# A change to a kernel

A Trainium2 kernel in Tile for eight cores. Each change is traced through the code before it is run; then its result is given, and at the end why.

## The inputs

From the reference program:

~~~python
D_MODEL = 1024
BATCH = 1
SEQ = 1024
DEPTH = 2
CTX_LEN = 256
GRID_W = 64
EPS = 1e-6
FOURIER_GROUPS = 4
FOURIER_GD = 64
FOURIER_W = FOURIER_GROUPS * FOURIER_GD
ATT_HEADS = 8
ATT_KV_HEADS = 2
ATT_GROUP = ATT_HEADS // ATT_KV_HEADS
HEAD_DIM = 64
ATT_W = ATT_HEADS * HEAD_DIM
ATT_KV_W = ATT_KV_HEADS * HEAD_DIM
HG_HEADS = 4
HG_DK = 64
HG_DV = 64
HG_W = HG_HEADS * HG_DK
MIX_W = FOURIER_W + ATT_W + HG_W
OFF_FOURIER = 0
OFF_Q = OFF_FOURIER + FOURIER_W
OFF_K = OFF_Q + ATT_W
OFF_V = OFF_K + ATT_KV_W
OFF_FF = OFF_V + ATT_KV_W
OFF_FB = OFF_FF + HG_W
OFF_I = OFF_FB + HG_W
OFF_HQ = OFF_I + HG_W
OFF_G = OFF_HQ + HG_W
PROJ_W = OFF_G + HG_W
D_FF = -(-8 * D_MODEL // (3 * 256)) * 256
ROPE_THETA = 10000.0
Q_BLOCK = 128
HG_CHUNK = 64
kernel_name = "hybrid_fourier_gqa_hgrn2_dit_prefix"
_drawn_inputs = setup_float32
def setup_float32(seed: int = 0) -> dict:
    key = jax.random.key(0)
    ks = jax.random.split(key, 18)
    nrm = jax.random.normal
    f32 = jnp.float32
    return {
        "x": nrm(ks[0], (BATCH, SEQ, D_MODEL), f32),
        "c": nrm(ks[1], (BATCH, D_MODEL), f32),
        "ctx": nrm(ks[2], (BATCH, CTX_LEN, D_MODEL), f32),
        "c_ctx": nrm(ks[3], (D_MODEL,), f32),
        "w_ada": nrm(ks[4], (DEPTH, D_MODEL, 6 * D_MODEL), f32) * D_MODEL ** -0.5,
        "b_ada": nrm(ks[5], (DEPTH, 6 * D_MODEL), f32) * 0.02,
        "w_in": nrm(ks[6], (DEPTH, D_MODEL, PROJ_W), f32) * D_MODEL ** -0.5,
        "w_four": nrm(ks[7], (DEPTH, FOURIER_W, FOURIER_W), f32) * FOURIER_W ** -0.5,
        "q_norm": 1.0 + 0.02 * nrm(ks[8], (DEPTH, HEAD_DIM), f32),
        "k_norm": 1.0 + 0.02 * nrm(ks[9], (DEPTH, HEAD_DIM), f32),
        "hg_lb_logits": 0.5 * nrm(ks[10], (2, DEPTH, HG_W), f32),
        "hg_norm": 1.0 + 0.02 * nrm(ks[11], (DEPTH, HG_DV), f32),
        "w_out": nrm(ks[12], (DEPTH, MIX_W, D_MODEL), f32) * MIX_W ** -0.5,
        "w_gate": nrm(ks[13], (DEPTH, D_MODEL, D_FF), f32) * D_MODEL ** -0.5,
        "w_up": nrm(ks[14], (DEPTH, D_MODEL, D_FF), f32) * D_MODEL ** -0.5,
        "w_down": nrm(ks[15], (DEPTH, D_FF, D_MODEL), f32) * D_FF ** -0.5,
        "final_norm": 1.0 + 0.02 * nrm(ks[16], (D_MODEL,), f32),
    }
def setup_float32(seed=0):
    import zlib
    import numpy as np
    out = dict(_drawn_inputs(seed))
    spreads = {}
    factors = {'ctx': 3.187, 'q_norm': 8.0, 'k_norm': 8.0, 'hg_norm': 8.0, 'final_norm': 2.841}
    for name, (base, spread) in spreads.items():
        noise = np.random.default_rng([zlib.crc32(name.encode()), seed]).standard_normal(out[name].shape)
        drawn = base * np.exp(spread * noise) if base else spread * noise
        out[name] = __import__('jax').numpy.asarray(drawn.astype(out[name].dtype))
    for name, factor in factors.items():
        out[name] = (out[name] * factor).astype(out[name].dtype)
    return out
def setup_inputs():
    return {k: jnp.asarray(v).astype(jnp.bfloat16) for k, v in setup_float32(0).items()}
~~~

## The kernel

This version passes the check below. Parts that the changes do not touch are left out, as marked.

~~~python
import contextlib
import numpy as np
import ml_dtypes
import concourse.bass as bass
from concourse import mybir
AF = mybir.ActivationFunctionType
ALU = mybir.AluOpType
AX = mybir.AxisListType
BF = mybir.dt.bfloat16
F16 = mybir.dt.float16
F32 = mybir.dt.float32
PSUM = bass.MemoryType.PSUM
# ... lines 13 to 16 left out
NX, NC_, T = 128, 32, 160
# ... lines 18 to 52 left out
def _fourier():
# ... lines 54 to 56 left out
    wa = []
    for half in range(2):
        fo = (32 * half + np.arange(32))[None, None, None, :]
        ang = 2 * np.pi * (f * fo / 64.0 + a * d / 8.0)
        wa.append(np.stack([np.cos(ang), -np.sin(ang)], 3).reshape(64, 8, 512))
    def second(n):
        nb = n // 8
# ... lines 64 to 90 left out
    st = contextlib.ExitStack()
    with st:
        _body(tc, nc, ins, outs, st)
def _body(tc, nc, ins, outs, st):
    pers = st.enter_context(tc.tile_pool(name="pers", bufs=1))
    work = st.enter_context(tc.tile_pool(name="work", bufs=1))
    small = st.enter_context(tc.tile_pool(name="small", bufs=2))
    arena = st.enter_context(tc.tile_pool(name="arena", bufs=1))
    wring = st.enter_context(tc.tile_pool(name="wring", bufs=WBUFS))
    sm = st.enter_context(tc.tile_pool(name="sm", bufs=8, space=PSUM))
    V, S, P, PE, SY = nc.vector, nc.scalar, nc.gpsimd, nc.tensor, nc.sync
    S.preload_act_table_set("natural_log_exp_and_others")
    bf_np, f16_np = ml_dtypes.bfloat16, np.float16
    def const(name, arr, dt, np_dt, eng=None):
        d = nc.inline_tensor(np.ascontiguousarray(arr.astype(np_dt)), name=name)
        t = pers.tile(list(arr.shape), dt, name=name + "_s")
        (eng or SY).dma_start(out=t[:], in_=d[:])
        return t
    def at(off, shape, dt, name):
        return arena.tile(shape, dt, name=name, tag=name, offset=off)
    x_in = at(40960, [128, 1024], BF, "x_in")
    c_in = at(43008, [32, 1024], BF, "c_in")
    SY.dma_start(out=x_in[:], in_=ins["x"][0])
    identb = const("identb", np.eye(128), BF, bf_np, S)
    crow = pers.tile([2, 128], BF, name="crow")
    SY.dma_start(out=crow[0:1, :], in_=ins["c"][:])
    S.dma_start(out=crow[1:2, :], in_=ins["c_ctx"][:].unsqueeze(0))
    SY.dma_start(out=c_in[:], in_=ins["ctx"][0])
    rows = pers.tile([102, 128], BF, name="rows")
    for i, nm in ((96, "q_norm"), (98, "k_norm"), (100, "hg_norm")):
        S.dma_start(out=rows[i:i + 2, :].rearrange("a (b f) -> a b f", b=2), in_=ins[nm][:].unsqueeze(1).broadcast_to([2, 2, 64]))
# ... lines 122 to 125 left out
    def wtile(src, after=None):
        w = wring.tile([128, 8, 256], BF, name="wt", tag="w")
        if after is not None:
            P.tensor_copy(w[0:1, 0, 0:1], after)
        return wfill(w, src)
    def ada_w(l, part, after=None):
        w = wring.tile([128, 2048], BF, name="wa_t", tag="w")
        if after is not None:
            P.tensor_copy(w[0:1, 0:1], after)
# ... lines 135 to 137 left out
    def in_w(l, after=None):
# ... lines 139 to 142 left out
    rot = const("rot", rot_np, F16, f16_np, P)
    pid = P.partition_id()
    rope_d = nc.inline_tensor(np.ascontiguousarray(rope_np.astype(f16_np)), name="rope")
    rope = pers.tile([128, 2, T], F16, name="rope_s")
    for i in range(2):
        P.dma_start(out=rope[:, i, :], in_=rope_d[bass.ds(pid, 1), i].rearrange("o p t -> (o p) t"))
    onesd = pers.tile([128, 128], BF, name="onesd")
    V.memset(onesd[:], 1.0 / 1024)
    ones64 = pers.tile([128, 128], BF, name="ones64")
    V.memset(ones64[:], 0.0)
    V.memset(ones64[0:64, 0:64], 1.0 / 64)
# ... lines 154 to 159 stand in the diff
    tpx = [sm.tile([128, 4, 128], BF, name=f"tpx{i}", tag="sm") for i in range(2)]
    tpc = sm.tile([128, 8, 32], BF, name="tpc", tag="sm")
    tpc_ = sm.tile([128, 2], BF, name="tpcc", tag="sm")
    tp = sm.tile([128, 102], BF, name="tp", tag="sm")
    cv = small.tile([128, 2], F32, name="cv", bufs=1)
    ec = small.tile([128, 2], F32, name="ec", bufs=1)
    with tc.manual_schedule(engines={mybir.EngineType.PE}):
        PE.transpose(tpc_[:], crow[:], identb[0:2, 0:2])
        V.tensor_copy(cv[:], tpc_[:])
        S.activation(ec[:], cv[:], AF.Exp, scale=-1.0)
        S.activation(ec[:], ec[:], AF.Ln, bias=1.0)
        S.activation(ec[:], ec[:], AF.Exp, scale=-1.0)
        V.tensor_mul(sc[:], ec[:], cv[:])
        for a in range(2):
            for k in range(4 * a, 4 * a + 4):
                PE.transpose(tpx[a][:, k % 4, :], x_in[:, 128 * k:128 * k + 128], identb[:])
            V.tensor_copy(xT[:, 4 * a:4 * a + 4, 0:NX], tpx[a][:])
# ... lines 177 to 182 stand in the diff
        with tc.collective(replica_groups=G, shared_outs=[o], sems=1) as cc:
            (r,) = cc.sems
            inc = cc.remote_dma_broadcast_einops(o, i, remote_sem=r, repeat=pat)
            cc.wait_inc(r, inc, acquire=[o])
    def alltoall(o, i):
        with tc.collective(replica_groups=G, shared_outs=[o], sems=1) as cc:
            (r,) = cc.sems
            inc = cc.remote_dma_broadcast_einops(o, i, remote_sem=r, rearrange="R P S F -> S P R F")
            cc.wait_inc(r, inc, acquire=[o])
    def ada_part(aws, dt, name):
        ap = sm.tile([128, 16 * len(aws), 2], F32, name="ap", tag="sm")
        for j, w in enumerate(aws):
            for b in range(16):
                PE.matmul(ap[:, 16 * j + b, :], w[:, 128 * b:128 * b + 128], sc[:], start=True, stop=True)
# ... lines 197 to 205 stand in the diff
            V.tensor_reduce(o, rv[:, :, 2 * at_:2 * at_ + 2 * nb].rearrange("p r (a b) -> p a b r", b=2), axis=AX.X, op=ALU.add)
            V.tensor_add(o, o, sv[:, BA + 48 * l + b0:BA + 48 * l + b0 + nb].unsqueeze(2).broadcast_to([128, nb, 2]))
            for which, lo in ((0, 8), (1, 32)):
                if b0 <= lo < b0 + nb:
                    V.tensor_scalar(sc1[l][:, which], mods[l][:, lo:lo + 8, :], 1.0, None, ALU.add)
            at_ += nb
    with tc.manual_schedule(engines={mybir.EngineType.PE}):
        snd0 = ada_part([aw], F32, "adas0")
# ... lines 214 to 220 stand in the diff
    V.memset(rows2[:], 0.0)
    identh = const("identh", np.eye(128), F16, f16_np, SY)
    lb = pers.tile([128, 4], F32, name="lb")
    def late_rows_load(after):
        P.tensor_copy(rows2[0:8, 0:1], after)
# ... lines 226 to 228 left out
    def late_rows():
        tp2 = sm.tile([128, 16], BF, name="tp2", tag="sm")
        PE.transpose(tp2[:], rows2[:], identb[0:16, 0:16])
        V.tensor_copy(sv[:, 102:112], tp2[:, 0:10])
        dl = small.tile([128, 1], F32, name="dl")
        V.tensor_sub(dl[:], sv[:, LBR:LBR + 1], sv[:, LBR + 1:LBR + 2])
        S.activation(dl[:], dl[:], AF.Exp)
# ... lines 236 to 251 stand in the diff
        mf = _decay_sums()
        consts["mf"] = const("mfc", mf, F16, f16_np)
        consts["mb"] = const("mbc", mf[::-1, :, ::-1], F16, f16_np)
# ... lines 255 to 266 stand in the diff
    def sumsq(d, n, ss):
        sq = small.tile([128, 2, T], BF, name="sq")
        S.activation(sq[:, :, 0:n], xT[:, d:d + 2, 0:n], AF.Square)
        for i in range(2):
            PE.matmul(ss[:, 0:n], onesd[:], sq[:, i, 0:n], start=(d + i == 0), stop=(d + i == 7))
    xcs = {}
    def scale_ctx(l, which, d):
        if (l, which) == (1, 1):
            return
        if d == 0:
            xcs[l, which] = work.tile([128, 8, NC_], F32, name="xc")
        P.tensor_mul(xcs[l, which][:, d:d + 2, :], xT[:, d:d + 2, NX:T], sc1[l][:, which, d:d + 2, 1:2].broadcast_to([128, 2, NC_]))
    def norm_mod(l, which, n, ss):
        r = small.tile([128, T], F32, name="rstd")
        xr = work.tile([128, 8, T], F16, name="xr", tag="xr")
        h = work.tile([128, 8, T], F16, name="h")
        sh = 0 if which == 0 else 24
        first = l == 0 and which == 0
        if n > NX:
            xc = work.tile([128, 8, NC_], F32, name="xc") if first else xcs[l, which]
        rsqrt(r[:, 0:n], ss[:, 0:n])
        if n > NX:
            for a, b in ((0, 4), (4, 8)):
                o = xc[:, a:b, :]
                if first:
                    P.tensor_mul(o, xT[:, a:b, NX:T], r[:, NX:T].unsqueeze(1).broadcast_to([128, b - a, NC_]))
                    P.tensor_mul(o, o, sc1[l][:, which, a:b, 1:2].broadcast_to([128, b - a, NC_]))
                else:
                    P.tensor_mul(o, o, r[:, NX:T].unsqueeze(1).broadcast_to([128, b - a, NC_]))
                P.tensor_add(h[:, a:b, NX:T], o, mods[l][:, sh + a:sh + b, 1:2].broadcast_to([128, b - a, NC_]))
        if first:
            for a, b in ((0, 4), (4, 8)):
                V.tensor_mul(xr[:, a:b, 0:NX], xT[:, a:b, 0:NX], r[:, 0:NX].unsqueeze(1).broadcast_to([128, b - a, NX]))
        for k in range(8):
            sk, hk = sc1[l][:, which, k, 0:1], mods[l][:, sh + k, 0:1]
            if first:
                if k % 2:
                    V.tensor_scalar(h[:, k, 0:NX], xr[:, k, 0:NX], sk, hk, ALU.mult, ALU.add)
                else:
                    S.activation(h[:, k, 0:NX], xr[:, k, 0:NX], AF.Identity, bias=hk, scale=sk)
            else:
                V.scalar_tensor_tensor(xr[:, k, 0:NX], xT[:, k, 0:NX], sk, r[:, 0:NX], ALU.mult, ALU.mult)
                if k % 2:
                    V.tensor_scalar(h[:, k, 0:NX], xr[:, k, 0:NX], hk, None, ALU.add)
# ... lines 311 to 320 left out
    def layer(l, wt, ss):
# ... lines 322 to 336 left out
        recv1 = at(0, [128, 8, 2, T], F16, "recv1")
        recv = at(5120, [128, 8, 3, T], F16, "recv")
# ... lines 339 to 354 left out
        def rotate(a, b):
            rp = sm.tile([128, 512], F32, name="rp", tag="sm")
            rv = rp[:, 0:160 * (b - a)].rearrange("p (a t) -> p a t", t=T)
# ... lines 358 to 367 left out
        with tc.manual_schedule(engines={mybir.EngineType.PE}):
# ... lines 369 to 395 left out
            dup(slice(64, 128), 0, proj_u(5), T)
            dup(slice(0, 64), 1, proj_u(7, n2), n2)
            dup(slice(0, 64), 2, proj_u(0, n2), n2)
            ps8 = proj(8, n2)
        flat = lambda ap: ap.rearrange("p r s t -> p r (s t)")
        with tc.collective(replica_groups=G, shared_outs=[flat(recv1[:]), flat(recv[:])], sems=2) as cc:
            incs = [cc.remote_dma_broadcast_einops(flat(o[:]), flat(i_[:]), remote_sem=cc.sems[q], rearrange="R P S F -> S P R F")
                    for q, (o, i_) in enumerate(((recv1, send1), (recv, send)))]
            for q, o in enumerate((recv1, recv)):
                cc.wait_inc(cc.sems[q], incs[q], acquire=[flat(o[:])])
        gv = ps8[:, :, 0:n2]
        S.activation(ge[:, :, 0:n2], gv, AF.Exp, scale=-1.0)
        S.activation(ge[:, :, 0:n2], ge[:, :, 0:n2], AF.Ln, bias=1.0)
        S.activation(ge[:, :, 0:n2], ge[:, :, 0:n2], AF.Exp, scale=-1.0)
        V.scalar_tensor_tensor(sg[:, :, 0:n2], ge[:, :, 0:n2], sv[:, HN + l:HN + l + 1], gv, ALU.mult, ALU.mult)
        def place_g():
            for b in range(2):
                for q in range(4):
                    P.tensor_copy(gt[96:128, 4 * b + q, 0:n2], sg[32 * q:32 * q + 32, b, 0:n2])
        if l == 0:
            mixer_consts()
        w4 = work.tile([128, 2, 256], BF, name="w4")
# ... lines 418 to 420 left out
        if l == 0:
            late_rows_load(recv1[0:8, 0, 0, 0:1])
            aw1 = [ada_w(l_, p_, recv[0:1, 0, 0, 0:1]) for l_, p_ in ((0, 1), (0, 2), (1, 0), (1, 1), (1, 2))]
        P.tensor_copy(wo[0:1, 0, 0:1], recv[0:1, 0, 0, 0:1])
        P.tensor_copy(wo[96:97, 0, 0:1], recv[96:97, 0, 0, 0:1])
        SY.dma_start(out=wo[0:64], in_=ins["w_out"][l][256:768].rearrange("(r p) n -> p r n", p=64))
        SY.dma_start(out=wo[96:128], in_=ins["w_out"][l][768:1024].rearrange("(r p) n -> p r n", p=32))
        mfc, mbc, masks, wa, c2x, c2c = (consts[k] for k in ("mf", "mb", "masks", "wa", "c2x", "c2c"))
        r8 = lambda ap: ap.rearrange("p (r t) -> p r t", r=8)
        cx = slice(1024, 1280)
        xk = lambda ap: ap.rearrange("p (r t) -> p r t", t=128)
        def augment():
            V.tensor_copy(xk(kaug[0:64, 0:1024]), recv1[0:64, :, 1, 0:NX])
            V.tensor_copy(xk(qaug[0:64, 0:1024]), recv1[0:64, :, 0, 0:NX])
            V.tensor_copy(r8(kaug[0:64, cx]), recv1[0:64, :, 1, NX:T])
            if l == 0:
# ... lines 437 to 453 stand in the diff
        kk = at(15360, [128, 1280], F16, "kk")
        qi = at(17920, [128, 1280], F16, "qi")
        ki = at(20480, [128, 1280], F16, "ki")
        nlt = at(23040, [128, 10, 128], F16, "nlt")
        kt = at(25600, [128, 10, 128], F16, "kt")
        def gslice(g):
            g0, g1 = GR[g]
            return g0, g1, 128 * (g1 - g0), slice(128 * g0, 128 * g1)
# ... lines 462 to 471 stand in the diff
            vw = (lambda ap: ap.rearrange("p (r t) -> p r t", t=128)) if g < 2 else r8
            zc = small.tile([128, 512], F16, name="zc")
# ... lines 474 to 496 stand in the diff
            tpl = sm.tile([128, 4, 128], F16, name="tpl", tag="sm")
            for c in range(g1 - g0):
                PE.transpose(tpl[:, c, :], nlh[:, 128 * c:128 * c + 128], identh[:])
            S.copy(nlt[:, g0:g1, :], tpl[:, 0:g1 - g0, :])
        vt = work.tile([128, 10, 32], F16, name="vt")
        def values():
            V.tensor_copy(r8(ev[96:128, 1]), recv[96:128, :, 1, NX:T])
            V.tensor_copy(r8(ev[64:128, 0]), recv[64:128, :, 2, NX:T])
            tpi = sm.tile([128, 10, 32], F16, name="tpi", tag="sm")
            for c in range(10):
                PE.transpose(tpi[:, c, :], recv[96:128, c, 1, 0:NX] if c < 8 else ev[96:128, 1, 128 * (c - 8):128 * (c - 7)], identh[96:128, 96:128])
            S.copy(vt[:], tpi[:])
            tpv = sm.tile([128, 10, 64], F16, name="tpv", tag="sm")
            for c in range(10):
                PE.transpose(tpv[:, c, :], recv[64:128, c, 2, 0:NX] if c < 8 else ev[64:128, 0, 128 * (c - 8):128 * (c - 7)], identh[64:128, 64:128])
            S.copy(vaug[:, :, 0:64], tpv[:])
        dec = work.tile([128, 10], F32, name="dec")
        c4 = lambda ap: ap.rearrange("p (c t) -> p c t", t=128)
        def inter(g):
            g0, g1, n, gs = gslice(g)
            eb = small.tile([128, 4, 2, 128], BF, name="eb")
            for c0 in range(g0, g1, 2):
                bg = sm.tile([128, 2, 2, 128], F32, name="bgi", tag="sm")
                for c in (c0, c0 + 1):
                    PE.matmul(bg[0:64, c - c0], nlt[:, c, 0:64], mfc[:, 6:8, :], start=True, stop=True)
                    PE.matmul(bg[64:128, c - c0], nlt[:, c, 64:128], mbc[:, 6:8, :], start=True, stop=True)
                S.activation(eb[:, c0 - g0:c0 - g0 + 2], bg[:], AF.Exp, scale=-1.0)
# ... lines 524 to 531 stand in the diff
            for c in range(g0, g1):
# ... lines 533 to 553 stand in the diff
            V.tensor_reduce(mn[:, r0:r1], mx[:, r0:r1, :], axis=AX.X, op=ALU.max, negate=True)
            rm = sm.tile([128, 4, 128], F32, name="rm", tag="sm")
            for r in range(r0, r1):
                PE.matmul(rm[64:65, r - r0, :], mn[:, r:r + 1], identb[:], start=True, stop=True)
            S.copy(xk(qaug[64:65, 128 * r0:128 * r1]), rm[64:65, 0:r1 - r0, :])
        def max_ctx():
            for r in range(2):
                sc_ = sm.tile([128, 256], F32, name="scx", tag="sm")
                PE.matmul(sc_[:], qaug[0:64, 1024 + 128 * r:1152 + 128 * r], kaug[0:64, cx], start=True, stop=True)
                V.reduce_max(mx[:, 8 + r, 0:1], sc_[:], axis=AX.X)
            V.tensor_copy(mx[:, 8:10, 1:3], mx[:, 8:10, 0:1].broadcast_to([128, 2, 2]))
        ovs = {}
        pts = {}
        def scores(hf, j):
            bg = sm.tile([128, 512], F32, name="bgs", tag="sm")
            PE.matmul(bg[:], kaug[:, 128 * j:128 * j + 128], qaug[:, 512 * hf:512 * hf + 512], start=True, stop=True)
            pt = arena.tile([128, 512], F16, name="pt", tag="pt", bufs=8, offset=40448)
            S.activation(pt[:], bg[:], AF.Exp)
            pts[hf, j] = pt
        def mix_v(hf, j):
            if j == 0:
                ovs[hf] = sm.tile([128, 512], F32, name="ov", tag="sm")
            PE.matmul(ovs[hf][:], vaug[:, j, :], pts[hf, j][:], start=(j == 0), stop=(j == 9), skip_group_check=True)
        def attend_out(hf):
            ov = ovs[hf]
            rc = work.tile([64, 512], F32, name="rc")
            S.activation(rc[:], ov[64:128], AF.Ln)
            S.activation(rc[:], rc[:], AF.Exp, scale=-1.0)
            V.tensor_mul(send2[0:64, 4 * hf:4 * hf + 4, 0:NX], ov[0:64].rearrange("p (r t) -> p r t", t=NX), rc[:].rearrange("p (r t) -> p r t", t=NX))
        def attend_ctx():
            ptc = work.tile([128, 2, 256], F16, name="ptc", tag="s3")
            for j in range(2):
                sc_ = sm.tile([128, 256], F32, name="scx", tag="sm")
                PE.matmul(sc_[:], kaug[:, 1024 + 128 * j:1152 + 128 * j], qaug[:, cx], start=True, stop=True)
                S.activation(ptc[:, j, :], sc_[:], AF.Exp)
            oc = sm.tile([128, 256], F32, name="ovc", tag="sm")
            for j in range(2):
                PE.matmul(oc[:], vaug[:, 8 + j, :], ptc[:, j, :], start=(j == 0), stop=(j == 1))
            rc = work.tile([64, 256], F32, name="rcc")
            S.activation(rc[:], oc[64:128, :], AF.Ln)
# ... lines 594 to 599 stand in the diff
            p = g % 2
            ee = at(32256 + 3072 * p, [128, 6, 256], BF, f"ee{p}")
            for c in (c0, c0 + 1):
                bg = sm.tile([128, 512], F32, name="bgd", tag="sm")
                PE.matmul(bg[0:64, :], nlt[:, c, 0:64], mfc[:, 0:4, :], start=True, stop=True)
                PE.matmul(bg[64:128, :], nlt[:, c, 64:128], mbc[:, 0:4, :], start=True, stop=True)
                o = slice(128 * (c - c0), 128 * (c - c0) + 128)
                S.activation(ee[:, 0:4, o], bg[:].rearrange("p (a t) -> p a t", a=4), AF.Exp, scale=-1.0)
            bg = sm.tile([128, 2, 2, 128], F32, name="bge", tag="sm")
            for c in (c0, c0 + 1):
# ... lines 610 to 615 stand in the diff
            V.tensor_mul(qb[:], ee[:, 0, :], hqc[:, gs])
            V.tensor_mul(kb[:], ee[:, 5, :], kk[:, gs])
            for i, w in enumerate((8, 16, 32, 64)):
                for lo, half in ((0, 1), (64, 0)):
                    vw = lambda ap: ap.rearrange("p (b h w) -> p b h w", h=2, w=w)[:, :, half, :]
                    V.tensor_mul(vw(qlev[lo:lo + 64, i, 256 * p:256 * p + 256]), vw(ee[lo:lo + 64, 1 + i, :]), vw(hqc[lo:lo + 64, gs]))
                P.tensor_mul(klev[:, i, :], ee[:, 1 + i, :], kk[:, gs])
            scaled[g] = (qb, kb, klev, qlev[:, :, 256 * p:256 * p + 256])
        abs_ = {}
        def chunk_a(c):
            qb, kb, klev, ql = scaled[c // 2]
            cs = slice(128 * (c % 2), 128 * (c % 2) + 128)
            ab = sm.tile([128, 4, 128], F32, name="ab", tag="sm")
            bb = sm.tile([128, 4, 128], F32, name="bb", tag="sm")
            PE.matmul(ab[:, 0, :], kb[0:64, cs], qb[0:64, cs], start=True, stop=True)
            for i in range(3):
                PE.matmul(ab[:, 1 + i, :], klev[:, i, cs], ql[:, i, cs], start=True, stop=True)
            PE.matmul(bb[:, 0, :], kb[64:128, cs], qb[64:128, cs], start=True, stop=True)
            PE.matmul(bb[:, 1, :], klev[:, 3, cs], ql[:, 3, cs], start=True, stop=True)
            am = small.tile([128, 6, 128], BF, name="am", bufs=3)
            V.tensor_mul(am[:, 0:4, :], ab[:], masks[:, 0:4, :])
            V.tensor_mul(am[:, 4:6, :], bb[:, 0:2, :], masks[:, 4:6, :])
            abs_[c] = (bb, am)
# ... lines 639 to 645 stand in the diff
                S.copy(send2[96:128, c, 0:NX], os)
            else:
                S.copy(send2[96:128, 4 * (c - 8):4 * (c - 8) + 4, NX:T], os.rearrange("p (r t) -> p r t", r=4))
        yys = {}
        def fourier_a(ctx):
# ... lines 651 to 659 stand in the diff
            for dh in range(2):
# ... lines 661 to 667 stand in the diff
            w4t = work.tile([128, 2, 256], BF, name="w4t")
            for jt in range(2):
                tpw = sm.tile([128, 256], BF, name="tpw", tag="sm")
                for ft in range(2):
                    PE.transpose(tpw[:, 128 * ft:128 * ft + 128], w4[:, ft, 128 * jt:128 * jt + 128], identb[:])
                S.copy(w4t[:, jt, :], tpw[:])
            w4o = wring.tile([128, 2, 1024], BF, name="w4o", tag="w")
            for ft in range(2):
                for hf in range(2):
                    ps4 = sm.tile([128, 512], F32, name="ps4", tag="sm")
                    for jt in range(2):
                        PE.matmul(ps4[:], w4t[:, jt, 128 * ft:128 * ft + 128], wof[:, jt, 512 * hf:512 * hf + 512], start=(jt == 0), stop=(jt == 1))
                    S.copy(w4o[:, ft, 512 * hf:512 * hf + 512], ps4[:])
            for q in range(4):
                SY.dma_start(out=wo[64:96].rearrange("p (a q) n -> p a q n", q=4)[:, :, q, :], in_=w4o[32 * q:32 * q + 32, :, :])
        recv2 = work.tile([128, 8, T], F16, name="recv2")
        tk = slice(0, n2)
        with tc.manual_schedule(engines={mybir.EngineType.PE, mybir.EngineType.DVE}):
            fold()
            augment()
            row_max(0)
# ... lines 689 to 752 stand in the diff
        osq = work.tile([128, 8, T], BF, name="osq", tag="s2")
        hr = work.tile([128, 4, T], F16, name="hr")
        hrf = work.tile([128, 4, T], F32, name="hrf", tag="s1")
        for a in (0, 2):
            ssb = sm.tile([128, 2, 256], F32, name="ssb", tag="sm")
            S.activation(osq[hs, 2 * a:2 * a + 4, 0:n2], recv2[hs, 2 * a:2 * a + 4, 0:n2], AF.Square)
            V.tensor_mul(recv2[hs, 2 * a:2 * a + 4, 0:n2], recv2[hs, 2 * a:2 * a + 4, 0:n2], gt[hs, 2 * a:2 * a + 4, 0:n2])
# ... lines 760 to 763 left out
            S.activation(hr[hs, a:a + 2, 0:n2], hrf[hs, a:a + 2, 0:n2], AF.Exp, scale=-0.5)
            hv4 = recv2[hs, 2 * a:2 * a + 4, 0:n2].rearrange("p (h i) t -> p h i t", i=2)
            V.tensor_mul(hv4, hv4, hr[hs, a:a + 2, 0:n2].unsqueeze(2).broadcast_to([32, 2, 2, n2]))
        def residual(ps, d, gi):
            V.scalar_tensor_tensor(xT[:, d, 0:NX], ps[:, 0:NX], mods[l][:, gi + d, 0:1], xT[:, d, 0:NX], ALU.mult, ALU.add)
            if n2 > NX:
                V.scalar_tensor_tensor(xT[:, d, NX:T], ps[:, NX:T], mods[l][:, gi + d, 1:2], xT[:, d, NX:T], ALU.mult, ALU.add)
        ss = sm.tile([128, T], F32, name="ss", tag="sm")
        for d in range(8):
            if d % 2 == 0:
                po = sm.tile([128, 2, 256], F32, name="po", tag="sm")
            for r in range(8):
                PE.matmul(po[:, d % 2, 0:n2], wo[:, r, 128 * d:128 * d + 128], recv2[:, r, 0:n2], start=(r == 0), stop=(r == 7))
# ... lines 777 to 782 left out
        aa = at(40960, [128, 22, T], BF, "aa")
        slots = [0]
        def fslot(shape):
            i = slots[0] % (WBUFS + EXTRA)
            slots[0] += 1
            if i < WBUFS:
                return wring.tile(shape, BF, name="fw", tag="w")
            w = arena.tile(shape, BF, name=f"fx{i}", tag=f"fx{i}_{len(shape)}_{shape[1]}", offset=4096 * (i - WBUFS))
            if slots[0] <= WBUFS + EXTRA:
                P.tensor_copy(w[0:1, 0, 0:1], recv2[0:1, 0, 0:1])
# ... lines 793 to 796 left out
            gu = [sm.tile([128, 2, 256], F32, name=f"gu{i}", tag="sm") for i in range(2)]
# ... lines 798 to 808 left out
        dn = [sm.tile([128, 2, 256], F32, name=f"dn{i}", tag="sm") for i in range(4)]
# ... lines 810 to 817 left out
        ss = sm.tile([128, T], F32, name="ss", tag="sm")
# ... lines 819 to 830 left out
    ss = sm.tile([128, T], F32, name="ss", tag="sm")
    for k in range(0, 8, 2):
        sumsq(k, T, ss)
    win1, ss = layer(0, win0, ss)
    _, ss = layer(1, win1, ss)
# ... lines 836 to 847 left out
    with tc.collective(replica_groups=G, shared_outs=[y[:] for y in yg], sems=4) as cc:
        incs = [cc.remote_dma_broadcast_einops(yg[q][:], yo[:, 256 * q:256 * q + 256], remote_sem=cc.sems[q], repeat="R P F -> S P R F")
# ... lines 850 to 854 left out
~~~

## The check

Each version is built for the chip and then run in the instruction-level simulator with its race detector on. The run must end, and the outputs must be finite and agree with the reference within bounds. A version can fail by a data race, a semaphore race, a deadlock, NaN or inf, wrong values, a read of memory that it has not written, or a refusal by the build. The simulator fills memory that was never written with NaN and refuses most reads of bytes that still belong to an earlier tile. Tile gives a tile its slot at its first write; tiles of one tag take their slots in the order in which the code first writes them, while other ready work may be reordered; a deadlock over slots is found when the kernel is built.

## Change 1, to the kernel above

~~~diff
--- before.py
+++ after.py
@@ -154,6 +154,14 @@
     V.memset(ones64[64:128, 64:128], 1.0 / 64)
     epst = pers.tile([128, 1], F32, name="epst")
     V.memset(epst[:], EPS)
+    kaug = pers.tile([128, 1280], F16, name="kaug")
+    qaug = pers.tile([128, 1280], F16, name="qaug")
+    qlev = pers.tile([128, 4, 512], BF, name="qlev")
+    vaug = pers.tile([128, 10, 128], F16, name="vaug")
+    wa = pers.tile([128, 8, 512], F16, name="wa_s")
+    V.memset(kaug[64:128, :], 0.0)
+    V.memset(kaug[64:65, :], 1.0)
+    V.memset(qaug[64:128, :], 0.0)
     sv = pers.tile([128, 120], F32, name="sv")
     sc = pers.tile([128, 2], F16, name="sc")
     xT = pers.tile([128, 8, T], F32, name="xT")
@@ -177,6 +185,9 @@
         for k in range(8):
             PE.transpose(tpc[:, k, :], c_in[:, 128 * k:128 * k + 128], identb[0:32, 0:32])
         S.copy(xT[:, :, NX:T], tpc[:])
+    V.memset(wa[64:128], 0.0)
+    P.memset(qlev[:], 0.0)
+    P.memset(vaug[:, :, 64:128], 1.0)
     mods = [pers.tile([128, 48, 2], F32, name=f"mods{i}") for i in range(2)]
     sc1 = [pers.tile([128, 2, 8, 2], F32, name=f"sc1{i}") for i in range(2)]
     def allgather(o, i, pat):
@@ -197,9 +208,9 @@
         snd = pers.tile([128, 16 * len(aws), 2], dt, name=name)
         S.copy(snd[:], ap[:])
         return snd
-    def ada_share(snd, rv, outs_):
-        n = snd.shape[1]
+    def ada_share(snd, rv):
         allgather(rv[:], snd[:].rearrange("p a b -> p (a b)"), "R P F -> S P R F")
+    def ada_mods(rv, outs_):
         at_ = 0
         for l, b0, nb in outs_:
             o = mods[l][:, b0:b0 + nb, :]
@@ -214,7 +225,8 @@
         PE.transpose(tp[:], rows[:], identb[0:102, 0:102])
     V.tensor_copy(sv[:, 0:102], tp[:])
     rv0 = pers.tile([128, 8, 32], F32, name="rv0")
-    ada_share(snd0, rv0, [(0, 0, 16)])
+    ada_share(snd0, rv0)
+    ada_mods(rv0, [(0, 0, 16)])
     win0 = in_w(0, snd0[0:1, 0, 0:1])
     V.tensor_scalar(sv[:, QN:QN + 2], sv[:, QN:QN + 2], 0.125, None, ALU.mult)
     rows2 = pers.tile([16, 128], BF, name="rows2")
@@ -236,16 +248,7 @@
         V.tensor_scalar(dl[:], dl[:], 1.0, None, ALU.add)
         V.reciprocal(lb[:, 0:1], dl[:])
         V.tensor_scalar(lb[:, 1:2], lb[:, 0:1], -1.0, 1.0, ALU.mult, ALU.add)
-    kaug = pers.tile([128, 1280], F16, name="kaug")
-    V.memset(kaug[64:128, :], 0.0)
-    V.memset(kaug[64:65, :], 1.0)
-    qaug = pers.tile([128, 1280], F16, name="qaug")
-    V.memset(qaug[64:128, :], 0.0)
     send2 = pers.tile([128, 8, T], F16, name="send2")
-    qlev = pers.tile([128, 4, 512], BF, name="qlev")
-    V.memset(qlev[:], 0.0)
-    vaug = pers.tile([128, 10, 128], F16, name="vaug")
-    V.memset(vaug[:, :, 64:128], 1.0)
     wo = pers.tile([128, 8, 1024], BF, name="wo")
     consts = {}
     def mixer_consts():
@@ -255,12 +258,10 @@
         consts["masks"] = const("masks", _masks(), BF, bf_np)
         wa_np, c2x_np, c2c_np = _fourier()
         wa_d = nc.inline_tensor(np.ascontiguousarray(wa_np.astype(f16_np)), name="wa")
-        wa = pers.tile([128, 8, 512], F16, name="wa_s")
-        V.memset(wa[64:128], 0.0)
         P.dma_start(out=wa[0:64], in_=wa_d[bass.ds(pid % 2, 1)].rearrange("o p a f -> (o p) a f"))
         consts["wa"] = wa
         consts["c2x"] = const("c2x", c2x_np, F16, f16_np)
-        consts["c2c"] = const("c2c", c2c_np, F16, f16_np)
+        consts["c2c"] = const("c2c", np.tile(c2c_np, (4, 1, 1, 1)), F16, f16_np)
     def rsqrt(o, i):
         S.activation(o, i, AF.Ln, bias=epst[0:128, :] if o.shape[0] == 128 else epst[96:128, :])
         S.activation(o, o, AF.Exp, scale=-0.5)
@@ -437,17 +438,21 @@
                 V.tensor_copy(r8(qaug[0:64, cx]), recv1[0:64, :, 0, NX:T])
         ev = work.tile([128, 2, 256], F16, name="ev", tag="s3")
         mx = work.tile([128, 10, 3], F32, name="mx")
-        def row_max(r):
-            for hf in range(2):
-                pr = slice(64 * hf, 64 * hf + 64)
-                bg = sm.tile([128, 512], F32, name="bgm", tag="sm")
-                PE.matmul(bg[:].rearrange("p (r t) -> p r t", r=4), recv1[pr, r, 0, 0:NX],
-                          recv1[pr, 4 * hf:4 * hf + 4, 1, 0:NX], start=True, stop=True)
-                V.reduce_max(mx[:, r, hf:hf + 1], bg[:], axis=AX.X)
+        def rmx(r, hf):
+            pr = slice(64 * hf, 64 * hf + 64)
+            bg = sm.tile([128, 512], F32, name="bgm", tag="sm")
+            PE.matmul(bg[:].rearrange("p (r t) -> p r t", r=4), recv1[pr, r, 0, 0:NX],
+                      recv1[pr, 4 * hf:4 * hf + 4, 1, 0:NX], start=True, stop=True)
+            V.reduce_max(mx[:, r, hf:hf + 1], bg[:], axis=AX.X)
+        def rmc(r):
             pr = slice(64 * (r % 2), 64 * (r % 2) + 64)
             sc_ = sm.tile([128, 256], F32, name="scx", tag="sm")
             PE.matmul(r8(sc_[:]), recv1[pr, r, 0, 0:NX], recv1[pr, :, 1, NX:T], start=True, stop=True)
             V.reduce_max(mx[:, r, 2:3], sc_[:], axis=AX.X)
+        def row_max(r):
+            rmx(r, 0)
+            rmx(r, 1)
+            rmc(r)
         tok = (slice(0, NX), slice(NX, T))
         GR = ((0, 4), (4, 8), (8, 10))
         hqc = at(12800, [128, 1280], F16, "hqc")
@@ -462,10 +467,13 @@
         nls = {}
         ers = {}
         def gates_k(g):
+            g0, g1, n, gs = gslice(g)
             if l == 0:
-                g0, g1, n, gs = gslice(g)
                 ew, er = ers[g]
                 (V if g == 0 else P).tensor_mul(kk[:, gs], ew[:, 0:n], er[:, 0:n])
+            else:
+                ew, er, nl = ers[g]
+                V.scalar_tensor_tensor(kk[:, gs], ew[:, 0:n], lb[:, 1:2], nl[:, 0:n], ALU.mult, ALU.mult)
         def gates(g):
             g0, g1, n, gs = gslice(g)
             src = (lambda s_: recv[:, g0:g1, s_, tok[0]]) if g < 2 else (lambda s_: recv[:, :, s_, tok[1]])
@@ -474,23 +482,27 @@
             V.tensor_scalar(vw(zc[:, 0:n]), src(0), -20.0, None, ALU.max)
             ew = arena.tile([128, 512], F32, name="ew", tag="ew", bufs=3, offset=40448)
             S.activation(ew[:, 0:n], zc[:, 0:n], AF.Exp, scale=-1.0)
-            nlh = small.tile([128, 512], F16, name="nlh", bufs=3)
-            er = small.tile([128, 512], BF, name="er", bufs=3) if l == 0 else small.tile([128, 512], F32, name="er1", bufs=1)
+            nlh = nls[g] = small.tile([128, 512], F16, name="nlh", bufs=3)
             if l == 0:
+                er = small.tile([128, 512], BF, name="er", bufs=3)
                 S.activation(nlh[:, 0:n], ew[:, 0:n], AF.Ln, bias=1.0)
                 S.activation(er[:, 0:n], nlh[:, 0:n], AF.Exp, scale=-1.0)
                 ers[g] = (ew, er)
             else:
-                nl = small.tile([128, 512], F32, name="nl", bufs=1)
+                nl = at(28160 + 2048 * g, [128, 512], F32, f"nl{g}")
+                er = at(34304 + 2048 * g, [128, 512], F32, f"er1{g}")
                 S.activation(nl[:, 0:n], ew[:, 0:n], AF.Ln, bias=1.0)
                 S.activation(er[:, 0:n], ew[:, 0:n], AF.Ln, bias=1.0, scale=lb[:, 0:1])
-                V.tensor_sub(nlh[:, 0:n], nl[:, 0:n], er[:, 0:n])
-                S.activation(nl[:, 0:n], nl[:, 0:n], AF.Exp, scale=-1.0)
-                V.scalar_tensor_tensor(kk[:, gs], ew[:, 0:n], lb[:, 1:2], nl[:, 0:n], ALU.mult, ALU.mult)
-            nls[g] = nlh
+                ers[g] = (ew, er, nl)
             if l == 0 or g < 2:
                 for lo in (0, 64):
                     P.tensor_copy(vw(hqc[lo:lo + 64, gs]), src(1)[0:64])
+        def gates_s(g):
+            if l:
+                g0, g1, n, gs = gslice(g)
+                ew, er, nl = ers[g]
+                V.tensor_sub(nls[g][:, 0:n], nl[:, 0:n], er[:, 0:n])
+                S.activation(nl[:, 0:n], nl[:, 0:n], AF.Exp, scale=-1.0)
         def gates_t(g):
             g0, g1, n, gs = gslice(g)
             nlh = nls[g]
@@ -524,8 +536,10 @@
             V.tensor_mul(c4(ki[:, gs]), eb[:, 0:g1 - g0, 1, :], c4(kk[:, gs]))
             if l == 0 or g < 2:
                 V.tensor_mul(c4(qi[:, gs]), eb[:, 0:g1 - g0, 0, :], c4(hqc[:, gs]))
-            P.tensor_copy(dec[0:64, g0:g1], eb[0:64, 0:g1 - g0, 0, 127])
-            P.tensor_copy(dec[64:128, g0:g1], eb[64:128, 0:g1 - g0, 0, 0])
+            f0 = (g0 + 2) % 10
+            P.tensor_copy(dec[0:64, f0:f0 + g1 - g0], eb[0:64, 0:g1 - g0, 0, 127])
+            for c in range(g0, g1):
+                P.tensor_copy(dec[64:128, 9 - c:10 - c], eb[64:128, c - g0, 0, 0:1])
         def inter_t(g):
             g0, g1, n, gs = gslice(g)
             tpk = sm.tile([128, 4, 128], F16, name="tpk", tag="sm")
@@ -533,21 +547,18 @@
                 PE.transpose(tpk[:, c - g0, :], ki[:, 128 * c:128 * c + 128], identh[:])
             S.copy(kt[:, g0:g1, :], tpk[:, 0:g1 - g0, :])
         sth = work.tile([128, 10, 32], BF, name="sth")
+        stt = work.tile([128, 10, 32], F32, name="stt")
+        kv = work.tile([128, 10, 32], F32, name="kvs")
         def states():
             kvt = sm.tile([128, 10, 32], F32, name="kv", tag="sm")
             for c in range(10):
-                PE.matmul(kvt[:, c, :], kt[:, c, :], vt[:, c, :], start=True, stop=True)
-            kv = work.tile([128, 10, 32], F32, name="kvs")
+                PE.matmul(kvt[0:64, (c + 2) % 10, :], kt[:, c, 0:64], vt[:, c, :], start=True, stop=True)
+                PE.matmul(kvt[64:128, 9 - c, :], kt[:, c, 64:128], vt[:, c, :], start=True, stop=True)
             S.copy(kv[:], kvt[:])
-            stt = work.tile([128, 10, 32], F32, name="stt")
-            orders = ((0, [8, 9, 0, 1, 2, 3, 4, 5, 6, 7]), (64, [9, 8, 7, 6, 5, 4, 3, 2, 1, 0]))
-            for lo, order in orders:
-                P.memset(stt[lo:lo + 64, order[0], :], 0.0)
+            P.memset(stt[:, 0, :], 0.0)
+        def chain():
             for i in range(9):
-                for lo, order in orders:
-                    c, nx = order[i], order[i + 1]
-                    hv = slice(lo, lo + 64)
-                    V.scalar_tensor_tensor(stt[hv, nx, :], stt[hv, c, :], dec[hv, c:c + 1], kv[hv, c, :], ALU.mult, ALU.add)
+                V.scalar_tensor_tensor(stt[:, i + 1, :], stt[:, i, :], dec[:, i:i + 1], kv[:, i, :], ALU.mult, ALU.add)
             P.tensor_copy(sth[:], stt[:])
         mn = work.tile([128, 10], BF, name="mn")
         def max_rows(r0, r1):
@@ -594,6 +605,7 @@
             S.activation(rc[:], rc[:], AF.Exp, scale=-1.0)
             V.tensor_mul(send2[0:64, :, NX:T], r8(oc[0:64, :]), r8(rc[:]))
         scaled = {}
+        ees = {}
         def decays(g):
             c0 = 2 * g
             gs = slice(128 * c0, 128 * c0 + 256)
@@ -610,6 +622,11 @@
                 PE.matmul(bg[0:64, c - c0], nlt[:, c, 0:64], mfc[:, 4:6, :], start=True, stop=True)
                 PE.matmul(bg[64:128, c - c0], nlt[:, c, 64:128], mbc[:, 4:6, :], start=True, stop=True)
             S.activation(ee[:, 4:6, :].rearrange("p a (c t) -> p c a t", t=128), bg[:], AF.Exp, scale=-1.0)
+            ees[g] = ee
+        def dec_mul(g):
+            gs = slice(256 * g, 256 * g + 256)
+            p = g % 2
+            ee = ees[g]
             qb = at(38400 + 512 * p, [128, 256], BF, f"qb{p}")
             kb = at(39424 + 512 * p, [128, 256], BF, f"kb{p}")
             klev = at(28160 + 2048 * p, [128, 4, 256], BF, f"klev{p}")
@@ -639,7 +656,8 @@
         def chunk_b(c):
             bb, am = abs_[c]
             os = bb[96:128, 2, :]
-            PE.matmul(os, sth[:, c, :], qi[:, 128 * c:128 * c + 128], start=True, stop=False)
+            PE.matmul(os, sth[0:64, (c + 2) % 10, :], qi[0:64, 128 * c:128 * c + 128], start=True, stop=False)
+            PE.matmul(os, sth[64:128, 9 - c, :], qi[64:128, 128 * c:128 * c + 128], start=False, stop=False)
             for i in range(6):
                 PE.matmul(os, vt[:, c, :], am[:, i, :], start=False, stop=(i == 5))
             if c < 8:
@@ -651,9 +669,12 @@
             nb, t_, c2 = (32, tok[1], c2c) if ctx else (128, tok[0], c2x)
             fy = sm.tile([128, 512], F32, name="fy", tag="sm")
             for a in range(8):
-                PE.matmul(fy[0:nb, :], recv[:, a, 2, t_], wa[:, a, :], start=(a == 0), stop=(a == 7))
+                if ctx:
+                    PE.matmul(fy[32 * (a % 4):32 * (a % 4) + 32, :], recv[:, a, 2, t_], wa[:, a, :], start=(a < 4), stop=(a >= 4))
+                else:
+                    PE.matmul(fy[:], recv[:, a, 2, t_], wa[:, a, :], start=(a == 0), stop=(a == 7))
             yy = yys[ctx] = work.tile([128, 8, 2, 32], F16, name="yy")
-            S.copy(yy[0:nb].rearrange("p a b c -> p (a b c)"), fy[0:nb, :])
+            S.copy(yy[:].rearrange("p a b c -> p (a b c)"), fy[:])
         def fourier_b(ctx):
             nb, t_, c2 = (32, tok[1], c2c) if ctx else (128, tok[0], c2x)
             yy = yys[ctx]
@@ -661,7 +682,7 @@
                 fo = sm.tile([128, 4, 128], F32, name="fo", tag="sm")
                 for d in range(4 * dh, 4 * dh + 4):
                     for ri in range(2):
-                        PE.matmul(fo[64:96, d % 4, 0:nb], yy[0:nb, d, ri, :], c2[:, d, ri, :], start=(ri == 0), stop=(ri == 1))
+                        PE.matmul(fo[64:96, d % 4, 0:nb], yy[:, d, ri, :], c2[:, d, ri, :], start=(ri == 0), stop=(ri == 1))
                 S.copy(send2[64:96, :, t_].rearrange("p s (e d) -> p s e d", d=8)[:, :, :, 4 * dh:4 * dh + 4],
                        fo[64:96, :, 0:nb].rearrange("p d (s e) -> p s e d", s=8))
         def fold():
@@ -689,64 +710,86 @@
             for g in range(3):
                 gates(g)
             row_max(1)
-            row_max(2)
+            gates_s(0)
+            gates_s(1)
+            if l == 0:
+                row_max(2)
             gates_k(0)
             gates_t(0)
+            gates_s(2)
+            gates_k(1)
             gates_t(1)
+            if l:
+                row_max(2)
             row_max(3)
+            gates_k(2)
+            gates_t(2)
             inter(0)
-            gates_k(1)
-            gates_t(2)
+            max_rows(0, 4)
+            values()
+            row_max(4)
             inter(1)
-            gates_k(2)
-            max_rows(0, 4)
+            row_max(5)
             inter(2)
-            values()
             decays(0)
             for g in range(3):
                 inter_t(g)
+            dec_mul(0)
             steps = [(hf, j) for hf in range(2) for j in range(10)]
             LOOK = 3
             for st_ in steps[:LOOK]:
                 scores(*st_)
-        with tc.manual_schedule(engines={mybir.EngineType.PE}):
             states()
             decays(1)
+            sndl = []
+            def ada_rest():
+                sndl.append(ada_part(aw1, F16, "adas1"))
+            def ada_gather():
+                rv1 = work.tile([128, 8, 160], F16, name="rv1", tag="xr")
+                sndl.append(rv1)
+                ada_share(sndl[0], rv1)
+            def back_a():
+                place_g()
+                alltoall(recv2[64:128, :, tk], send2[64:128, :, tk])
             plan = [
-                (0, lambda: row_max(4)), (0, lambda: fourier_a(False)), (1, lambda: row_max(5)),
-                (2, lambda: chunk_a(0)), (2, lambda: row_max(6)), (3, lambda: fourier_b(False)),
-                (3, lambda: row_max(7)), (3, lambda: chunk_b(0)), (4, lambda: chunk_a(1)), (4, lambda: decays(2)),
-                (5, lambda: chunk_b(1)), (5, lambda: chunk_a(2)), (6, lambda: max_rows(4, 8)),
-                (6, lambda: chunk_b(2)), (6, lambda: chunk_a(3)), (7, lambda: decays(3)),
-                (8, lambda: chunk_b(3)), (8, lambda: chunk_a(4)), (9, lambda: chunk_b(4)), (9, lambda: chunk_a(5)),
-                (11, lambda: chunk_b(5)), (11, lambda: chunk_a(6)), (12, lambda: chunk_b(6)), (12, lambda: chunk_a(7)),
-                (13, lambda: chunk_b(7)),
+                (0, row_max, 6), (0, chain), (0, fourier_a, False),
+                (1, dec_mul, 1), (1, chunk_a, 0),
+                (2, row_max, 7), (2, decays, 2),
+                (3, chunk_a, 1), (3, chunk_b, 0),
+                (4, max_rows, 4, 8), (4, fourier_b, False), (4, chunk_b, 1),
+                (5, dec_mul, 2), (5, chunk_a, 2),
+                (6, chunk_a, 3), (6, chunk_b, 2), (6, decays, 3),
+                (7, chunk_b, 3),
+                (8, dec_mul, 3), (8, chunk_a, 4),
+                (9, chunk_a, 5), (9, chunk_b, 4),
+                (10, chunk_b, 5),
+                (11, chunk_a, 6),
+                (12, chunk_a, 7), (12, chunk_b, 6),
+                (13, chunk_b, 7),
             ]
             if l == 0:
-                sndl = []
                 plan += [
-                    (4, max_ctx), (6, lambda: fourier_a(True)), (8, lambda: max_rows(8, 10)), (10, lambda: decays(4)),
-                    (9, lambda: fourier_b(True)), (10, lambda: sndl.append(ada_part(aw1, F16, "adas1"))),
-                    (14, lambda: chunk_a(8)), (15, lambda: chunk_b(8)), (15, lambda: chunk_a(9)), (14, attend_ctx),
-                    (16, lambda: chunk_b(9)),
+                    (5, fourier_a, True), (7, max_ctx), (8, max_rows, 8, 10), (8, fourier_b, True), (9, decays, 4),
+                    (10, ada_rest), (11, dec_mul, 4), (12, ada_gather), (14, chunk_a, 8), (15, chunk_a, 9), (15, chunk_b, 8),
+                    (15, attend_ctx), (16, chunk_b, 9), (16, back_a),
                 ]
-            last = 17 if l == 0 else 14
-            plan += [(last, place_g), (last, lambda: alltoall(recv2[64:128, :, tk], send2[64:128, :, tk]))]
+            else:
+                plan += [(13, back_a)]
             items = {}
-            for at_, f_ in plan:
-                items.setdefault(at_, []).append(f_)
+            for k_, f_, *a_ in plan:
+                items.setdefault(k_, []).append((f_, a_))
             for i, st_ in enumerate(steps):
-                for it in items.get(i, []):
-                    it()
+                for f_, a_ in items.get(i, []):
+                    f_(*a_)
                 if i + LOOK < 20:
                     scores(*steps[i + LOOK])
                 mix_v(*st_)
-                if i == 9:
+                if i == 10:
                     attend_out(0)
+            if l == 0:
+                ada_mods(sndl[1], [(0, 16, 32), (1, 0, 48)])
             attend_out(1)
             alltoall(recv2[0:64, :, tk], send2[0:64, :, tk])
-            if l == 0:
-                ada_share(sndl[0], work.tile([128, 8, 160], F16, name="rv1", tag="xr"), [(0, 16, 32), (1, 0, 48)])
         if l == 0:
             late_rows()
         hs = slice(96, 128)
~~~

### Trace

1. The hunks in order:
 - kaug, qaug, qlev, vaug and `wa` move up in `pers`, and their memsets move with them (two now on GpSimd).
 - `ada_share` splits into a gather and `ada_mods`.
 - `mixer_consts` uses the outer `wa`; `c2c` is tiled four times over partitions.
 - `row_max` is split into `rmx` and `rmc`.
 - `gates` splits off `gates_s`; layer 1 puts nl and er1 in the arena at 28160 and 34304.
 - `dec`, `kvt` and `stt` are re-indexed by step; `states` splits off `chain`.
 - `decays` splits off `dec_mul`.
 - `chunk_b` replaces one K=128 state matmul by two K=64 matmuls into `os`.
 - Context Fourier uses four quadrants.
 - The plan is retimed, with VectorE in manual order throughout.

2. Moved constants. Is anything read before it is written? kaug rows 64:128 and row 64, qaug rows 64:128, `wa[64:128]`, all of qlev and `vaug[:, :, 64:128]` are memset before either layer. `P.dma_start(out=wa[0:64]` still fills the rest. `mixer_consts` no longer assigns `wa`, so the name resolves to `_body`'s tile. GpSimd writes SBUF only. The tiled c2c adds partitions and no bytes per partition.

3. Layer 1 gates. nl occupies 28160 to 34304 and er1 34304 to 40448. Later tenants are klev (28160 to 32256), ee0 and ee1 (32256 to 38400), qb and kb (38400 to 40448). The last reader of er is `gates_s(2)` and of nl `gates_k(2)`; both precede `decays(0)` in the order written. ew (40448 to 46592) is last read by `gates_k`, before the first `scores` writes pt there. nlh[g] is first written in `gates_s(g)`: 0 and 1 come before `gates_t(0)`, and 2 before `gates_t(2)`. `gates_k(0..2)` all precede `inter(0)`, so kk is written. Earlier occupants of those offsets may stand in omitted lines; nothing printed conflicts.

4. State indices. Forward slots: c=8 gives (8+2)%10=0, c=9 gives 1, c=0 gives 2, c=7 gives 9, which is the old order 8,9,0,...,7. Backward: c=9 gives 0, c=0 gives 9. For dec, g=0 fills 2:6, g=1 fills 6:10, g=2 fills 0:2. The backward copy at c=4 writes column 5 from `eb[64:128, 0, 0, 0:1]`, and both sides are [64,1]. `chain` runs i=0 to 8 and writes slots 1 to 9, slot 0 being memset in `states`. The values agree with the old recurrence. `kvt` halves use K=128 and different output quadrants, one column tile each, so their bits are independent.

5. Context Fourier. a=0 starts quadrant 0, a=3 quadrant 3; a=4 and a=7 add to quadrants 0 and 3. The Trainium skill's PSUM page puts the written bits per bank and quadrant, so these starts do not clear one another. All rows use K=128, so only column tiles differ, which that page permits in one bank. The copy reads 128 written partitions, and the tiled c2c sums the four partials in `fourier_b`. Correct.

6. Decay lifetimes. `decays(2)` at trip 2 overwrites ee0 after `dec_mul(0)`; `decays(3)` at trip 6 overwrites ee1 after `dec_mul(1)` at 1. `dec_mul(2)` at 5 rewrites qb0, klev0 and qlev half 0; their readers, chunks 0 and 1, are at 1 and 3. `dec_mul(3)` at 8 follows `chunk_a(3)` at 6, and `dec_mul(4)` at 11 follows `chunk_a(5)` at 9. yy: a(False) at 0, b(False) at 4, a(True) at 5, b(True) at 8.

7. Can PSUM slots deadlock? TensorE and VectorE both follow code order, so a cycle needs more than eight tiles live at one point. At trip 10, ov0 and ov1 overlap because `attend_out(0)` runs after `mix_v`; with at most two bb, one ab and a few transients the count stays under eight. `scores` for hf=1 first issues at trip 7 (7+3=10); `max_rows(4, 8)` is at 4, after rows 6 (trip 0) and 7 (trip 2). max_ctx at 7 precedes max_rows(8,10) at 8. `sth` is ready from trip 0, and its first reader is at 3.

8. Sends. Layer 0 has chunk_b(9) then back_a at 16, in that order; layer 1 has chunk_b(7) then back_a at 13. fourier_b(True) at 8 has filled rows 64:96. rv1 takes tag "xr" at 12, is read by `ada_mods` after the loop, and layer 0's xr is already consumed. Each core runs the same collective order. These close.

9. `chunk_b`'s new pair:
`PE.matmul(os, sth[0:64, (c + 2) % 10, :], qi[0:64, ...], start=True, stop=False)`
`PE.matmul(os, sth[64:128, 9 - c, :], qi[64:128, ...], start=False, stop=False)`
Operands start at partitions 0 and 64 with K=64, so the first uses row tile 0 and the second row tile 64, both 64 rows by 32 columns. Both write `bb[96:128, 2, :]`: the same bank, quadrant 3, the same 128 columns. For c=0 the slots are 2 and 9, for c=4 6 and 5, for c=7 9 and 2; the bank is shared each time. What separates the writes? They are consecutive on TensorE, and no other engine's result stands between them.

10. Does queue order suffice? The Trainium skill's TensorE page says matmuls on distinct row groups run concurrently, starting about 4 ns apart; issue and completion in order do not keep their streams apart. Its PSUM page says different row tiles may not access one bank at the same time, that software must synchronise them, and that such writes into one bank and quadrant raise a collision. Tile gives two TensorE instructions queue order only, which does not cover row tiles. Accumulation adds no wait.

11. Do other places share this? `rmx` and `rmc` allocate a separate tile per half. `chunk_a` puts `kb[0:64]` in ab and `kb[64:128]` in bb, with K=128 matmuls between. The old state matmul used all 128 rows. Among the printed lines only the new pair places two row tiles of one tiling mode in one bank back to back. The next matmul, with vt, uses K=128 and spans both row groups.

12. Weighing. Indices, lifetimes, slots and the plan closed. The remaining fault is the unordered pair of row-tile writes in `chunk_b`, first met for c=0 in layer 0 at trip 3 and repeated for every chunk. The arithmetic is right if the two are executed in sequence, so wrong values are less likely than a reported bank conflict. The forecast is a PSUM conflict between TensorE writes; the uncertainty is whether the detector tracks row tiles on one engine.

Verdict before the run: it fails with a data race (chance of passing: 32 in 100).

### Result

The version failed with a data race.

~~~text
concourse.bass_interp.WorkerRaceCondition: Worker process crashed during simulation: 1 (exit code 1), 2 (exit code 1), 3 (exit code 1), 4 (exit code 1), 5 (exit code 1), 6 (exit code 1), 7 (exit code 1), 8 (exit code 1)
Worker 1 raised bass_rust.PsumBankConflict: PSUM bank conflict (core 0): PE WRITE(bb_982) and the earlier PE WRITE(bb_982) both use PSUM bank 5, partitions 96-127, and nothing orders them: the earlier instruction is PE instruction #728 and engine PE is only synchronized with PE instructions through #710. PSUM collision: two Tensor Engine matmuls from different row tiles (stationary operands at SBUF partitions 0 and 64, tiling mode 64x32) write the same PSUM bank quadrant (partitions 96-127 and 96-127) without ordering. The PE array runs different row tiles of one tiling mode concurrently; on t [cut]
Prior Instruction I-1037 :  PE Matmult wait:S[DVE_88]>=135 out=[dt.float32@bb_982_set+49408:[[512, 32], [1, 128]]] in=[dt.float16@qi_595_set:[[1280, 64], [1, 128]], dt.bfloat16@sth_601_set+64:[[320, 64], [1, 32]]] start_tensor_calc=True stop_tensor_calc=False tile_size=(64, 32) tile_position=(0, 96) ldweights=False  layer=timed_kernel
Current Instruction I-1038 :  PE Matmult out=[dt.float32@bb_982_set+49408:[[512, 32], [1, 128]]] in=[dt.float16@qi_595_set+81920:[[1280, 64], [1, 128]], dt.bfloat16@sth_601_set+20768:[[320, 64], [1, 32]]] start_tensor_calc=False stop_tensor_calc=False tile_size=(64, 32) tile_position=(64, 96) ldweights=False  layer=timed_kernel
Prior Instruction Traceback:
File "kernel.py", line 93, in kernel
_body(tc, nc, ins, outs, st)
File "kernel.py", line 877, in _body
win1, ss = layer(0, win0, ss)
File "kernel.py", line 783, in layer
f_(*a_)
File "kernel.py", line 659, in chu
~~~

## Trying a fix

Steps 9 and 10 found this fault. I-1037 and I-1038 are the two `chunk_b` state matmuls, at row positions 0 and 64, both at column position 96 in `bb_982`, bank 5. The repair stores `sth` by chunk again, so that one K=128 matmul serves while `chain` keeps its merged steps.

~~~diff
--- before.py
+++ after.py
@@ -560,5 +560,8 @@
             for i in range(9):
                 V.scalar_tensor_tensor(stt[:, i + 1, :], stt[:, i, :], dec[:, i:i + 1], kv[:, i, :], ALU.mult, ALU.add)
-            P.tensor_copy(sth[:], stt[:])
+            V.tensor_copy(sth[0:64, 0:8, :], stt[0:64, 2:10, :])
+            V.tensor_copy(sth[0:64, 8:10, :], stt[0:64, 0:2, :])
+            for c in range(10):
+                V.tensor_copy(sth[64:128, c, :], stt[64:128, 9 - c, :])
         mn = work.tile([128, 10], BF, name="mn")
         def max_rows(r0, r1):
@@ -657,6 +660,5 @@
             bb, am = abs_[c]
             os = bb[96:128, 2, :]
-            PE.matmul(os, sth[0:64, (c + 2) % 10, :], qi[0:64, 128 * c:128 * c + 128], start=True, stop=False)
-            PE.matmul(os, sth[64:128, 9 - c, :], qi[64:128, 128 * c:128 * c + 128], start=False, stop=False)
+            PE.matmul(os, sth[:, c, :], qi[:, 128 * c:128 * c + 128], start=True, stop=False)
             for i in range(6):
                 PE.matmul(os, vt[:, c, :], am[:, i, :], start=False, stop=(i == 5))
~~~

The forward copies realise (c + 2) % 10 and the backward ones 9 - c, so the K=128 product holds both sums and no pair of row tiles remains in `os`. Twelve VectorE copies replace one GpSimd copy; they follow `chain` in the manual order, before the first reader at trip 3, and add no tile or byte. The chief risk is a race or wrong value later in the run, which the first stop at chunk work of layer 0 could hide. Chance of passing: 76 in 100.

The patched version passed the check.

The run confirms that one K=128 matmul removes the pair and that nothing the first fault hid fails; the patched version was not run on a chip. It cures the fault and keeps `chain` merged over both directions. It gives up the single whole-tile copy on GpSimd: twelve copies now stand in VectorE's manual order at trip 0. No other printed place needs mending.

## Why change 1 failed

The rule that decides is in the Trainium skill's PSUM page: different row tiles of one tiling mode must not write the same bank and quadrant at the same time, and software has to keep them apart. Before the change, one K=128 state matmul covered all rows, so a single instruction wrote the sum.

The fault is real on a chip too: that page measured error 1004 for such writes at four or more fp32 columns, and here there are 128.

The trace in hindsight. The forecast was right: step 9 found the pair and step 10 decided it. Step 12's doubt, "whether the detector tracks row tiles on one engine", is settled: it does, and it reports c=0 in layer 0 as forecast. The offsets show it: 64 is slot 2, and 20768 = 64·320 + 9·32 is slot 9.

Step 7's "stays under eight" was not added up tile by tile, and step 3 left the earlier arena tenants to omitted lines. The failing version was built and reached the simulator, so no deadlock over slots was found. The patched version keeps the plan and the offsets and passed, which bears out the steps on indices, lifetimes and sends as far as the check goes. No second fault showed.

To carry over. When a full-height matmul is split into half-height ones by partition range, check whether the halves start at different SBUF row tiles and write one PSUM bank and quadrant; TensorE's issue order does not separate them. The same holds for any two matmuls from different row tiles of one tiling mode, whether or not they came from a split.
